# A change to a kernel

A Trainium2 kernel in Tile. Each change is traced through the code before it is run; then its result is given, and at the end why.

## The inputs

From the reference program:

~~~python
D_MODEL = 1024
BATCH = 1
SEQ = 512
DEPTH = 1
CHUNK = 64
Q_BLOCK = 128
N_MEM = 256
EPS = 1e-6
GLA_HEADS = 4
GLA_DK = D_MODEL // 16
GLA_DV = D_MODEL // 8
GLA_LOWRANK = 16
GLA_TAU = 16.0
FOX_HEADS = 8
FOX_DH = D_MODEL // 16
MEM_HEADS = 4
MEM_DH = D_MODEL // 8
D_FF = 4 * D_MODEL
N_BRANCH = 3
GLA_K = GLA_HEADS * GLA_DK
GLA_V = GLA_HEADS * GLA_DV
FOX_W = FOX_HEADS * FOX_DH
MEM_W = MEM_HEADS * MEM_DH
PROJ_SIZES = (GLA_K, GLA_K, GLA_V, GLA_V, GLA_LOWRANK, FOX_W, FOX_W, FOX_W, FOX_HEADS, MEM_W, N_BRANCH * D_MODEL)
D_IN = 2 * GLA_K + 2 * GLA_V + GLA_LOWRANK + 3 * FOX_W + FOX_HEADS + MEM_W + N_BRANCH * D_MODEL
kernel_name = "hybrid_gla_fox_memory_gated_block"
_drawn_inputs = setup_inputs
def setup_inputs(seed: int = 0) -> dict:
    key = jax.random.key(seed)
    ks = jax.random.split(key, 20)
    f32 = jnp.float32
    def nrm(k, shape, fan_in):
        return jax.random.normal(k, shape, f32) * (fan_in ** -0.5)
    def gain(k, shape):
        return 1.0 + 0.02 * jax.random.normal(k, shape, f32)
    L = DEPTH
    return {
        "x": jax.random.normal(ks[0], (BATCH, SEQ, D_MODEL), f32),
        "mem": jax.random.normal(ks[1], (BATCH, N_MEM, D_MODEL), f32),
        "g_mix": gain(ks[2], (L, D_MODEL)),
        "w_in": nrm(ks[3], (L, D_MODEL, D_IN), D_MODEL),
        "w_alpha_up": nrm(ks[4], (L, GLA_LOWRANK, GLA_K), GLA_LOWRANK),
        "b_alpha": 0.02 * jax.random.normal(ks[5], (L, GLA_K), f32),
        "b_forget": jax.random.uniform(ks[6], (L, FOX_HEADS), f32, 1.0, 5.0),
        "g_gla_head": gain(ks[7], (L, GLA_HEADS, GLA_DV)),
        "g_mem": gain(ks[8], (L, D_MODEL)),
        "w_mem_kv": nrm(ks[9], (L, D_MODEL, 2 * MEM_W), D_MODEL),
        "w_gla_o": nrm(ks[10], (L, GLA_V, D_MODEL), GLA_V),
        "w_fox_o": nrm(ks[11], (L, FOX_W, D_MODEL), FOX_W),
        "w_mem_o": nrm(ks[12], (L, MEM_W, D_MODEL), MEM_W),
        "w_out": nrm(ks[13], (L, D_MODEL, D_MODEL), D_MODEL),
        "g_ffn": gain(ks[14], (L, D_MODEL)),
        "w_ff1": nrm(ks[15], (L, D_MODEL, D_FF), D_MODEL),
        "w_ff2": nrm(ks[16], (L, D_FF, D_MODEL), D_FF),
        "g_final": gain(ks[17], (D_MODEL,)),
    }
def setup_inputs(seed=0):
    import zlib
    import numpy as np
    out = dict(_drawn_inputs(seed))
    spreads = {}
    factors = {'g_mix': 3.76,
     'b_alpha': 8.0,
     'g_gla_head': 23.076,
     'g_mem': 8.0,
     'g_ffn': 11.998,
     'g_final': 8.231}
    for name, (base, spread) in spreads.items():
        noise = np.random.default_rng([zlib.crc32(name.encode()), seed]).standard_normal(out[name].shape)
        drawn = base * np.exp(spread * noise) if base else spread * noise
        out[name] = __import__('jax').numpy.asarray(drawn.astype(out[name].dtype))
    for name, factor in factors.items():
        out[name] = (out[name] * factor).astype(out[name].dtype)
    return out
~~~

## The kernel

This version passes the check below. Parts that the changes do not touch are left out, as marked.

~~~python
from contextlib import ExitStack
from functools import partial
from itertools import chain, islice
import concourse.bass as bass
import concourse.tile as tile
from concourse import mybir
from concourse._compat import with_exitstack
F32 = mybir.dt.float32
F32R = mybir.dt.float32r
U8 = mybir.dt.uint8
BF16 = mybir.dt.bfloat16
AF = mybir.ActivationFunctionType
ALU = mybir.AluOpType
AX = mybir.AxisListType
P = 128
D = 1024
S = 512
M = 256
KT = D // P
NT = S // P
NF = 32
EPS = 1e-6
NEG = -1e30
LINE = 128
OFF = {"gq": 0, "gk": 256, "gv": 512, "gg": 1024, "ga": 1536, "fq": 1552, "fk": 2064,
       "fv": 2576, "ff": 3088, "mq": 3096, "gate_gla": 3608, "gate_fox": 4632, "gate_mem": 5656}
def chunk_list():
# ... lines 28 to 37 left out
    L += [("N", "w_in", 2 * j, OFF["gv"]) for j in range(4)]
    for n, c in (("gg", 4), ("mq", 4)):
        L += [("T", "w_in", OFF[n] + P * j) for j in range(c)]
    for g, o in (("gate_fox", "w_fox_o"), ("gate_mem", "w_mem_o"), ("gate_gla", "w_gla_o")):
        for j in range(KT):
            L.append(("T", "w_in", OFF[g] + P * j))
            if j % 2 == 0:
                L.append(("O", o, j // 2))
# ... lines 46 to 52 left out
def hybrid_block(ctx, tc, chunks, wst, xT, memT, xN, cols, gffn, gfin, wup, cst, out):
    nc = tc.nc
    PSUM = bass.MemoryType.PSUM
    index = {c: i for i, c in enumerate(chunks)}
    uid = [0]
    def nm(s):
        uid[0] += 1
        return f"{s}_{uid[0]}"
    cp = ctx.enter_context(tc.tile_pool(name="const", bufs=1))
    wp = ctx.enter_context(tc.tile_pool(name="weights", bufs=3))
    pmm = ctx.enter_context(tc.tile_pool(name="pmm", bufs=4, space=PSUM))
    pa = ctx.enter_context(tc.tile_pool(name="pa", bufs=4, space=PSUM))
    dram = ctx.enter_context(tc.tile_pool(name="dram", bufs=1, space=bass.MemoryType.DRAM))
    def pool(name, side=None, bufs=1):
        return tc.tile_pool(name=name, bufs=bufs, side=side, reuse_waits="tile")
    def mmt(shape=None):
        return pmm.tile(shape or [P, 512], F32, tag="mm", name=nm("mm"))
    def at_(shape=None):
# ... lines 71 to 83 stand in the diff
    tsum = {(n, q): dram.tile([2, P, 1024], F32, name=f"T{n}_{q}") for q in range(1, 4) for n in (1, 2, 3, 4)}
    def sum_ops():
        for q in range(1, 4):
            for n, src, add in ((1, "11", 0), (3, "12", 0), (1, "12", 1), (3, "22", 1), (2, 1, 0), (2, "22", 1), (4, 2, 0),
                                (4, "21", 1)):
                i = index["F", q, 0, src] if isinstance(src, str) else None
                yield tsum[n, q], tsum[src, q] if i is None else wst[i:i + 2], add
    sums = sum_ops()
    chunk_n = [0]
    def next_sum(after):
        chunk_n[0] += 1
        op = next(sums, None) if chunk_n[0] > 8 and chunk_n[0] % 2 else None
        if op is not None:
            to, src, add_ = op
            if add_:
                d = nc.gpsimd.dma_start(to, src, accum_op=ALU.add, max_dma_last_dim=8192)
            else:
                d = nc.gpsimd.dma_start(to, src)
# ... lines 102 to 108 left out
    def split_w(raw):
        hi = wp.tile([P, 1024], F32R, tag="hi", name=nm("whi"))
        lo = wp.tile([P, 1024], F32R, tag="lo", name=nm("wlo"))
        cast = nc.scalar.copy(hi, raw)
        nc.vector.tensor_tensor(lo, raw, f(hi), op=ALU.subtract)
# ... lines 114 to 118 left out
        nc.tensor.matmul(ps, lh, rh, start=start, stop=False)
        nc.tensor.matmul(ps, lh, rl, start=False, stop=False)
        nc.tensor.matmul(ps, ll, rh, start=False, stop=stop)
    def gT(key, rhi, rlo, evac, n=S):
        hi, lo = (t.rearrange("p (k c) -> p k c", k=KT) for t in (get_w(key) if isinstance(key[0], str) else key))
        ps = mmt()
# ... lines 125 to 129 left out
    def gN(keys, lhs, nt, mk, evac, tail=1, get=None):
        pss = [mk() for _ in range(nt)]
        n = len(keys)
        steps = [[j] for j in range(n - tail)] + [list(range(n - tail, n))]
        for js in steps:
            ws = {j: [t.rearrange("p (k c) -> p k c", k=2) for t in (get or get_w)(keys[j])] for j in js}
            for t in range(nt):
                for j in js:
                    for kk in range(2):
                        k = 2 * j + kk
                        a, b = lhs(k, slice(t * P, (t + 1) * P))
                        mm3(pss[t], a, b, ws[j][0][:, kk, :], ws[j][1][:, kk, :], k == 0, k == 2 * n - 1)
                        if k == 2 * n - 1:
                            evac(t, pss[t])
                        yield
    def run(*gens):
# ... lines 146 to 159 stand in the diff
    def split(hi, lo, src):
        nc.scalar.copy(hi, src)
        return nc.vector.tensor_tensor(lo, src, f(hi), op=ALU.subtract).ins
    def sq_cols(pool_, src, n, k, accs, pool_ks, tag):
        e = 1 if k in pool_ks else 0
        eng = nc.gpsimd if e else nc.vector
        if accs[e] is None:
            accs[e] = pool_.tile([P, n], F32, tag=f"{tag}_acc{e}", name=nm("acc"))
            nc.scalar.activation(accs[e], src[:, k, :], AF.Square)
        else:
            sq = pool_.tile([P, n], F32, tag=f"{tag}_sq{e}", name=nm("sq"), bufs=2)
            nc.scalar.activation(sq, src[:, k, :], AF.Square)
            eng.tensor_tensor(accs[e], accs[e], sq, op=ALU.add)
    def rms_cols(pool_, accs, n):
        accs = [a for a in accs if a is not None]
        ps = at_()
        for t in range(n // P):
            for i, a in enumerate(accs):
                nc.tensor.matmul(ps[:, t:t + 1], a[:, t * P:(t + 1) * P], ones[:, 0:1], start=i == 0, stop=i == len(accs) - 1)
        return rsqrt(pool_, ps[:, :n // P], 1.0 / D, n // P)
    def rsqrt(pool_, ss, inv, n):
        ms = pool_.tile([P, n], F32, tag="ms", name=nm("ms"), bufs=2)
        r = pool_.tile([P, n], F32, tag="rr", name=nm("rr"), bufs=2)
        nc.vector.tensor_scalar(ms, ss, inv, EPS, op0=ALU.mult, op1=ALU.add)
        nc.gpsimd.tensor_tensor(r, ms, mhalf[:, :n], op=ALU.pow)
        return r
    def bcast_rows(pool_, r, n, rb):
        ps = at_()
        for t in range(n // P):
            dg = pool_.tile([P, P], F32, tag="dg", name=nm("dg"), bufs=2)
            nc.scalar.mul(dg, ident, r[:, t:t + 1])
            nc.tensor.matmul(ps[:, t * P:(t + 1) * P], ones, dg, start=True, stop=True)
        nc.scalar.copy(rb, ps[:, :n])
# ... lines 193 to 196 left out
    uhi = up.tile([P, KT, S], F32R, tag="uhi", name="uhi")
    ulo = up.tile([P, KT, S], F32R, tag="ulo", name="ulo")
# ... lines 199 to 202 left out
    gkT = [gp.tile([P, S], F32, name=f"gkT{j}") for j in range(2)]
    gqT = [gp.tile([P, S], F32, name=f"gqT{j}") for j in range(2)]
    gv = gp.tile([P, NT, 512], F32, name="gv")
    sg = [gp.tile([P, S], F32, name=f"sg{j}") for j in range(4)]
    ofh = [ofp.tile([P, S], F32R, name=f"ofh{j}") for j in range(4)]
    ofl = [ofp.tile([P, S], F32R, name=f"ofl{j}") for j in range(4)]
# ... lines 209 to 212 left out
    with pool("front") as fp:
        rmb = gv[:, 0, 0:M]
        rxb = fp.tile([P, S], F32, name="rxb")
        memr = fp.tile([P, KT, M], F32, name="memr")
        xr = fp.tile([P, KT, S], F32, name="xr")
        pre = {}
        def lead(key, n, i):
            if key not in pre:
                late = index[key] > 2
                pre[key] = [(fp if late else wp).tile([P, 1024], F32, tag="lead" if late else "raw", name=nm("raw"),
                                                      bufs=2 if late else 3)]
                pre[key] += [wp.tile([P, 1024], F32R, tag=g, name=nm(g)) for g in ("hi", "lo")]
            sl = slice(i * 1024 // n, (i + 1) * 1024 // n)
            raw, hi, lo = (t[:, sl] for t in pre[key])
            nc.sync.dma_start(raw, wst[index[key]][:, sl])
            nc.scalar.copy(hi, raw)
            nc.vector.tensor_tensor(lo, raw, f(hi), op=ALU.subtract)
# ... lines 230 to 235 left out
        ps = at_()
        for _ in range(12):
            nc.tensor.matmul(ps, wz[:, :P], wz, start=True, stop=True)
        nc.scalar.activation(warm, warm, AF.Exp)
        nc.sync.dma_start(cols_s, cols)
        macc, xacc = [None, None], [None, None]
        for j in range(4):
            nc.sync.dma_start(memr[:, 2 * j:2 * j + 2], memT[:, 2 * j:2 * j + 2])
            for k in (2 * j, 2 * j + 1):
                nc.scalar.mul(mxh[:, k, :], memr[:, k, :], gmem[:, k:k + 1])
                nc.vector.scalar_tensor_tensor(mxl[:, k, :], memr[:, k, :], gmem[:, k:k + 1], f(mxh[:, k, :]),
                                               op0=ALU.mult, op1=ALU.subtract)
                if k == 2 * j:
# ... lines 249 to 262 stand in the diff
        get_plain = get_w
        def get_first(key):
            return pre[key][1:] if key in pre else get_plain(key)
        get_w = get_first
        UP = (2, 5)
        def mk_evac(h):
            raw = mk_raw(h)
            nc.vector.tensor_tensor(raw, raw, rmb, op=ALU.mult)
            split(mkh[:, h, :], mkl[:, h, :], raw)
        def mk_raw(h):
            return gkT[h // 2][:, (h % 2) * M:(h % 2) * M + M]
        def mk_proj(h):
            run(gT(("T", "w_mem_kv", P * h), mxh, mxl, lambda ps: nc.scalar.copy(mk_raw(h), ps[:, :M]), n=M))
            for k in (2 * h, 2 * h + 1):
                sq_cols(fp, xr, S, k, xacc, (1, 2, 3), "x")
                if k in UP:
                    nc.scalar.mul(xr[:, k, :], xr[:, k, :], gmix[:, k:k + 1])
        def mv_evac(t, ps):
            nc.scalar.mul(gqT[t], ps, rm[:, t:t + 1])
        mk_proj(0)
        mk_proj(1)
        rm = rms_cols(fp, macc, M)
# ... lines 285 to 291 stand in the diff
        rx = rms_cols(fp, xacc, S)
        for _ in range(5):
            next(mv)
        bcast_rows(fp, rx, S, rxb)
        for k in range(KT):
            ut = fp.tile([P, S], F32, tag="ut", name=nm("ut"), bufs=3)
            if k in UP:
                nc.gpsimd.tensor_tensor(ut, xr[:, k, :], rxb, op=ALU.mult)
            else:
                nc.vector.scalar_tensor_tensor(ut, xr[:, k, :], gmix[:, k:k + 1], rxb, op0=ALU.mult, op1=ALU.mult)
            u_end = split(uhi[:, k, :], ulo[:, k, :], ut)
        run(mv)
        get_w = get_plain
        def mem_split():
            for h in range(4):
                mk_evac(h)
            for t in range(2):
                split(mvh[:, t, :], mvl[:, t, :], gqT[t])
    with pool("fox") as xp:
        gaT = xp.tile([P, S], F32, tag="tt", name="gaT")
        def low_rank():
# ... lines 313 to 315 left out
            nc.scalar.copy(both, raw)
            low = slice(64, P)
            nc.vector.tensor_tensor(w3[:, :, low], raw3[:, :, low], f(w3[:, :, low]), op=ALU.subtract)
# ... lines 319 to 334 left out
        def decay_logs():
            for t in range(NT):
                z = at_()[:, :264]
# ... lines 338 to 343 left out
            nc.vector.tensor_tensor(lf, lf, ab[:, :, 256:], op=ALU.subtract)
            nc.vector.tensor_tensor(la, la, ab[:, :, :256], op=ALU.subtract)
        def decay_sums():
            ps = at_()
# ... lines 348 to 358 left out
        def decay_rows():
            psT = at_()
            nc.tensor.transpose(psT[:32, :P], Fc.rearrange("p t h -> p (t h)"), ident)
            nc.scalar.mul(nF, psT[:32, :P], -1.0)
            for t, (i, j) in enumerate(SLOTS):
                src = nF[8 * t:8 * t + 8, :]
                for b in (i, j):
                    if b is not None:
                        nc.scalar.dma_start(dF[:, b, :], src)
        V = xp.tile([P, NT, 8, 64], F32, name="V")
        PT = [xp.tile([P, 1280], F32, name=f"PT{e}") for e in range(2)]
        Pts = [[xp.tile([P, P * (i + 1)], F32, name=f"P{e}{i}") for i in range(NT)] for e in range(2)]
        QK = {}
        half = [slice(64 * e, 64 * e + 64) for e in range(2)]
        def fox_pair(j):
            Q, K = QK[j] = [[xp.tile([P, S], F32R, tag=f"{a}{b}", name=nm(a), bufs=2) for b in "hl"] for a in "QK"]
            def q_evac(ps):
                nc.scalar.mul(Q[0], ps, 0.125)
                nc.vector.scalar_tensor_tensor(Q[1], ps, 0.125, f(Q[0]), op0=ALU.mult, op1=ALU.subtract)
            yield from proj(OFF["fq"] + P * j, q_evac)
            yield from proj(OFF["fk"] + P * j, lambda ps: split(*K, ps))
        live = {}
        def fox_rows(j):
            live["F", j] = []
            for e in range(2):
                h = 2 * j + e
                F = xp.tile([P, 8, P], F32, tag="nFb", name=nm("nFb"), bufs=4)
                nc.scalar.dma_start(F[:, :7, :], dF[h:h + 1, :7, :].to_broadcast([P, 7, P]))
                diag = F[:, 2:8, :].rearrange("p (a b) c -> p a b c", a=2)[:, :, 0:2, :]
                m = cmask.rearrange("p (a b c) -> p a b c", a=1, b=1).to_broadcast([P, 2, 2, P])
                nc.gpsimd.tensor_tensor(diag, diag, m, op=ALU.add)
                live["F", j].append(F)
            live["s", j] = [[xp.tile([P, NT], F32, tag=f"{n}{e}", name=nm(n), bufs=2) for n in ("mx", "rs", "ri")]
                            for e in range(2)]
        def fox_scores(j, i):
            (qh, ql), (kh, kl) = QK[j]
            n = P * (i + 1)
            w = max(n, 256)
            sl = slice(i * P, (i + 1) * P)
            pss = [at_() for _ in range(2)]
            for a, (q, k) in enumerate(((qh, kh), (qh, kl), (ql, kh))):
                for e in range(2):
                    nc.tensor.matmul(pss[e][:, :w], q[half[e], sl], k[half[e], :w], start=a == 0, stop=a == 2)
            for e in range(2):
                F, Pt, ps = live["F", j][e], Pts[e][i], pss[e]
                mx, rs, ri = live["s", j][e]
                shape = "p (a b c) -> p a b c"
                if i == 3:
                    x, y, z = F.rearrange("p (a b) c -> p a b c", a=2)[:, :, 0:2, :],                         ps.rearrange(shape, a=2, b=2), Pt.rearrange(shape, a=2, b=2)
                elif i == 1:
                    x, y, z = F[:, 0:6, :].rearrange("p (a b) c -> p a b c", a=2)[:, :, 0, :],                         ps[:, :n].rearrange("p (a c) -> p a c", a=2), Pt.rearrange("p (a c) -> p a c", a=2)
                else:
                    x = F[:, 0:3, :] if i else F[:, 6:7, :]
                    x, y, z = x.rearrange("p a c -> p (a c)"), ps[:, :n], Pt
                nc.vector.tensor_tensor_reduce(out=z, in0=y, in1=x, scale=-1.0, scalar=3e38,
                                               op0=ALU.add, op1=ALU.min, accum_out=mx[:, i:i + 1])
                nc.scalar.activation(Pt, Pt, AF.Exp, bias=mx[:, i:i + 1], scale=-1.0, accum_out=rs[:, i:i + 1])
            for e in range(2):
# ... lines 417 to 435 stand in the diff
                for e in range(2):
                    nc.tensor.matmul(po[half[e], kt * P:], V[:, kt, 2 * j + e, :], PT[e][:, c0:c0 + S - kt * P],
                                     start=kt == 0, stop=kt == 3, skip_group_check=True)
            split(ofh[j], ofl[j], po)
        def v_evac(t, ps):
            nc.scalar.copy(V[:, t, :, :].rearrange("p h d -> p (h d)"), ps)
        def gla_q(j):
            return proj(OFF["gq"] + P * j, lambda ps: nc.scalar.mul(gqT[j], ps, 0.125))
        def gla_k(j):
            return proj(OFF["gk"] + P * j, lambda ps: nc.scalar.copy(gkT[j], ps))
        def gla_g(j):
            def evac(ps):
                tt = xp.tile([P, S], F32, tag="tt", name=nm("tt"))
                nc.scalar.activation(tt, ps, AF.Tanh, scale=0.5)
                nc.vector.scalar_tensor_tensor(sg[j], tt, 1.0, ps, op0=ALU.add, op1=ALU.mult)
                nc.vector.tensor_scalar(sg[j], sg[j], ghead[:, j:j + 1], 0.5, op0=ALU.mult, op1=ALU.mult)
# ... lines 452 to 454 left out
        pair = fox_pair(0)
        with tc.issue_after(u_end):
            next(pair)
            mem_split()
        run(pair)
        decay_logs()
        fv = v_chunks(OFF["fv"], v_evac)
        run(islice(fv, 14))
        decay_sums()
        run(islice(fv, 2))
        decay_rows()
# ... lines 466 to 486 stand in the diff
    edge.tile([P, 112], F32, name="edge_pad")
    mp = mst.enter_context(pool("merge", side="right"))
    acc = [mp.tile([P, S], F32, name=f"acc{j}") for j in range(KT)]
    ogp = mst.enter_context(pool("ogla", side="right"))
    ogh = [ogp.tile([P, S], F32R, name=f"ogh{j}") for j in range(4)]
    ogl = [ogp.tile([P, S], F32R, name=f"ogl{j}") for j in range(4)]
    omst = ExitStack()
    omp = omst.enter_context(pool("omem", side="right"))
    omh = [omp.tile([P, S], F32R, name=f"omh{j}") for j in range(4)]
    oml = [omp.tile([P, S], F32R, name=f"oml{j}") for j in range(4)]
    def branch(gate, wo, oh, ol, n, last=None):
        cur = {}
        def gate_evac(ps):
            cur["th"] = th = mp.tile([P, S], F32, tag="th", name=nm("th"))
            nc.scalar.activation(th, ps, AF.Tanh, scale=0.5)
        for j in range(KT):
            yield from gT(("T", "w_in", OFF[gate] + P * j), uhi, ulo, gate_evac)
            th = cur["th"]
            if j % 2 == 0:
                ow = [t.rearrange("p (j k c) -> p j k c", j=2, k=4) for t in get_w(("O", wo, j // 2))]
            py = mmt()
            for k in range(4):
                mm3(py, ow[0][:, j % 2, k, :], ow[1][:, j % 2, k, :], oh[k], ol[k], k == 0, k == 3)
                if k < 3:
                    yield
            if n == 0:
                nc.vector.scalar_tensor_tensor(acc[j], th, 1.0, py, op0=ALU.add, op1=ALU.mult)
            else:
                nc.vector.scalar_tensor_tensor(th, th, 1.0, py, op0=ALU.add, op1=ALU.mult)
                nc.gpsimd.tensor_tensor(acc[j], acc[j], th, op=ALU.add)
            if last is not None:
                h, l = last
                nc.scalar.mul(h[:, j, :], acc[j], 0.5)
                nc.vector.scalar_tensor_tensor(l[:, j, :], acc[j], 0.5, f(h[:, j, :]), op0=ALU.mult, op1=ALU.subtract)
            yield
    with pool("mematt") as ap:
        sc = float(P) ** -0.5
        st = {}
        def mem_q(h):
            def evac(ps):
                st["q", h] = [ap.tile([P, S], F32R, tag=g, name=nm(g), bufs=2) for g in ("qh", "ql")]
                split(*st["q", h], ps)
            return proj(OFF["mq"] + P * h, evac)
        def mem_scores(h):
            qh, ql = st["q", h]
            mx = ap.tile([P, NT], F32, tag="mx", name=nm("mx"), bufs=2)
            rs = ap.tile([P, NT], F32, tag="rs", name=nm("rs"), bufs=2)
            ri = ap.tile([P, NT], F32, tag="ri", name=nm("ri"), bufs=2)
            if h == 0:
                ap.tile([P, LINE - 48], F32, name="stat_pad")
            Pm = st["p", h] = ap.tile([P, NT, M], F32, tag="Pm", name=nm("Pm"), bufs=2)
            for g in range(2):
                ps = at_([P, 2, M])
                for i in range(2):
                    sl = slice((2 * g + i) * P, (2 * g + i + 1) * P)
                    mm3(ps[:, i, :], qh[:, sl], ql[:, sl], mkh[:, h, :], mkl[:, h, :], True, True)
                m2 = mx[:, 2 * g:2 * g + 2]
                nc.vector.tensor_reduce(m2, ps, axis=AX.X, op=ALU.max)
                nc.vector.tensor_scalar(m2, m2, -sc, None, op0=ALU.mult)
# ... lines 546 to 550 left out
            for t in range(NT):
                nc.vector.tensor_scalar(Pm[:, t, :], Pm[:, t, :], ri[:, t:t + 1], None, op0=ALU.mult)
        def mem_turn(h):
            Pm = st["p", h]
            ph, pl = st["t", h] = [ap.tile([P, 2, S], F32R, tag=g, name=nm(g), bufs=1) for g in ("ph", "pl")]
            for m in range(2):
                pt = at_()
                for t in range(NT):
                    nc.tensor.transpose(pt[:, t * P:(t + 1) * P], Pm[:, t, m * P:(m + 1) * P], ident)
                split(ph[:, m, :], pl[:, m, :], pt)
        def mem_values(h):
            ph, pl = st["t", h]
            po = at_()
            for m in range(2):
                sl = slice(h * P, (h + 1) * P)
                mm3(po, mvh[:, m, sl], mvl[:, m, sl], ph[:, m, :], pl[:, m, :], m == 0, m == 1)
            split(omh[h], oml[h], po)
        run(mem_q(0))
        steps = []
        for h in range(6):
# ... lines 571 to 619 stand in the diff
                    for e in range(2):
                        h = 2 * j + e
                        nc.tensor.matmul(pv[o][half[e], t, :], kdT[half[o], t, half[e]], gv[half[o], t, h * P:(h + 1) * P],
                                         start=True, stop=True)
            nc.vector.tensor_copy(prev[:, 1, :], pv[0][:, 0, :])
# ... lines 625 to 664 stand in the diff
            on = gs["o", h]
# ... lines 666 to 681 stand in the diff
    hN = [hp.tile([P, D], F32, name=f"h{t}") for t in range(NT)]
    hss = small(hp, 2 * NT, "hss").rearrange("p (t c) -> p t c", c=2)
    gf = hp.tile([P, D], F32, tag="gf", name="gf")
    nc.sync.dma_start(gf, gffn)
    def sumsq(sq, src, t, c, n):
        nc.scalar.activation(sq, src[:, 512 * c:512 * c + 512], AF.Square, accum_out=hss[:, t, n:n + 1])
        if n == 0:
            nc.vector.tensor_scalar(hss[:, t, 0:1], hss[:, t, 0:1], 1.0 / D, EPS, op0=ALU.mult, op1=ALU.add)
    def rms_tile(pool_, t):
        ms = pool_.tile([P, 1], F32, tag="ms", name=nm("ms"), bufs=2)
        r = pool_.tile([P, 1], F32, tag="rr", name=nm("rr"), bufs=2)
        nc.vector.tensor_scalar(ms, hss[:, t, 1:2], 1.0 / D, hss[:, t, 0:1], op0=ALU.mult, op1=ALU.add)
        nc.gpsimd.tensor_tensor(r, ms, mhalf[:, :1], op=ALU.pow)
        return r
    u2 = [up.tile([P, 4, 4, 256], F32R, tag=g, name=n) for g, n in (("uhi", "u2h"), ("ulo", "u2l"))]
    with pool("outp") as op_:
        mh = op_.tile([P, KT, S], F32R, name="mh")
        ml = op_.tile([P, KT, S], F32R, name="ml")
        for t in range(NT):
            nc.sync.dma_start(hN[t], xN[t * P:(t + 1) * P, :])
        run(branch("gate_gla", "w_gla_o", ogh, ogl, 2, last=(mh, ml)))
# ... lines 703 to 706 left out
        def res_evac(c):
            def go(t, ps):
                cs = slice(512 * c, 512 * c + 512)
                nc.vector.tensor_tensor(hN[t][:, cs], hN[t][:, cs], ps, op=ALU.add)
                sumsq(op_.tile([P, 512], F32, tag="hsq", name=nm("hsq"), bufs=2), hN[t], t, c, c)
                if c == 1:
                    r = rms_tile(op_, t)
                    un[t] = op_.tile([P, D], F32, tag="un", name=nm("un"), bufs=2)
                    for g in range(2):
                        gs_ = slice(512 * g, 512 * g + 512)
                        nc.vector.scalar_tensor_tensor(un[t][:, gs_], hN[t][:, gs_], r, gf[:, gs_], op0=ALU.mult, op1=ALU.mult)
            return go
        un = {}
        def own_w(key):
            hi, lo = (op_.tile([P, 1024], F32R, tag=g, name=nm(g), bufs=4) for g in ("fhi", "flo"))
# ... lines 722 to 725 left out
        run(gN([("N", "w_out", 2 * j, 0) for j in range(4)], of(mh, ml), NT, at_, res_evac(0)))
        c1 = gN([("N", "w_out", 2 * j, 512) for j in range(4)], of(mh, ml), NT, mmt, res_evac(1), tail=4, get=out_w)
        run(islice(c1, 24))
        ws = [[t.rearrange("p (k c) -> p k c", k=KT) for t in own_w(("T", "w_ff1", P * j))] for j in range(2)]
        def u2_turn(t):
            for g in range(2):
                pt = at_([P, 4, P])
                for k in range(4):
                    nc.tensor.transpose(pt[:, k, :], un[t][:, (4 * g + k) * P:(4 * g + k + 1) * P], ident)
                sl = slice(t % 2 * P, t % 2 * P + P)
                last = split(*(x[:, 2 * g + t // 2, :, sl] for x in u2), pt)
                nc.scalar.copy(plain[t // 2, g].rearrange("p (k t) -> p k t", k=4)[:, :, sl], pt)
            return last
        first = [mmt() for _ in ws]
        def half(j, i, ks=range(KT)):
            sl = slice(256 * i, 256 * i + 256)
            for k in ks:
                mm3(first[j][:, sl], ws[j][0][:, k, :], ws[j][1][:, k, :], *(x[:, 2 * (k // 4) + i, k % 4, :] for x in u2),
                    k == 0, k == KT - 1)
        u2_turn(0)
        run(islice(c1, 5))
        u2_turn(1)
        run(c1)
        u2_turn(2)
        half(0, 0)
        half(1, 0, range(4))
        norm_end = u2_turn(3)
        half(1, 0, range(4, KT))
        half(0, 1)
        half(1, 1)
    ORDER = (1, 2, 5, 6, 3, 7, 4)
    with pool("ff") as yp:
# ... lines 758 to 765 left out
            return yp.tile([P, S], F32, tag="sq", name=nm("sq"), bufs=2)
        def sub(to, x, y):
            nc.vector.tensor_tensor(to, x, y, op=ALU.subtract)
        def add(to, x, op=ALU.add):
# ... lines 770 to 790 left out
        def plain_evac(j, ps):
            i, a, to = j // 4, j % 4 // 2, od if j % 2 else ev
            sq = scratch()
# ... lines 794 to 799 left out
        def plain_tile(j):
# ... lines 801 to 808 left out
            to = ps.rearrange("p (h t) -> p h t", h=2)
# ... lines 810 to 813 left out
        def u2_sums():
# ... lines 815 to 818 left out
            for k in range(2):
                sl = slice(512 * k, 512 * k + 512)
# ... lines 821 to 928 left out
        def factor(q, n, i):
            if n in (2, 3):
                return ring(wst[index["B", q, i, {2: "21", 3: "22"}[n]]])
            to, x = {1: (b11, None), 5: (b11, "12"), 6: (b11, "22"), 7: (b12, "22"), 4: (b11, "21")}[n]
            if x is not None:
                send(to[i], wst[index["B", q, i, x]])
            return split_b(to[i])
        def second_product(q):
            for at, n in enumerate(ORDER):
                keep = n in (1, 5)
                if not keep:
                    ps = [mmt() for _ in range(2)]
                else:
                    ps = held.setdefault(n, [at_() for _ in range(2)] if q == 0 else None)
                end = q == NQ - 1 and n == ORDER[-1]
                for js in ([[0, 1]] if end else [[0], [1]]):
                    w = {i: [x.rearrange("p (k c) -> p k c", k=2) for x in factor(q, n, i)] for i in js}
                    for t in range(2):
                        for i in js:
                            for k in range(2):
                                sl = slice(256 * k + t * P, 256 * k + t * P + P)
                                mm3(ps[t], ch[i][:, LEFT[n], sl], cl[i][:, LEFT[n], sl], w[i][0][:, k, :], w[i][1][:, k, :],
                                    i == k == 0 and not (keep and q), i == k == 1 and (not keep or q == NQ - 1))
                        if js[-1] == 1 and not (keep and q < NQ - 1):
# ... lines 953 to 971 left out
        for q in range(1, NQ):
            first_product(q, 0)
            load_blocks(q)
            if q == NQ - 1:
                gl = hp.tile([P, D], F32, tag="gf", name="gl")
                nc.sync.dma_start(gl, gfin)
                for t in range(2):
                    add(C(1, 0, t), R7[t])
                    add(C(1, 1, t), R7[t], ALU.subtract)
            first_product(q, 1)
            second_product(q)
def layout(inputs):
    import numpy as np
    W = {n: np.asarray(inputs[n])[0] for n in ("w_in", "w_mem_kv", "w_gla_o", "w_fox_o", "w_mem_o", "w_out", "w_ff1", "w_ff2")}
    x = np.asarray(inputs["x"])[0]
    mem = np.asarray(inputs["mem"])[0]
    chunks = chunk_list()
    wst = np.zeros((len(chunks), P, 1024), np.float32)
    for i, c in enumerate(chunks):
# ... lines 991 to 994 left out
        elif c[0] == "B":
            _, q, h, (kh, ch) = c
            j = 8 * q + 4 * h + int(kh) - 1
            cs = slice(512 * (int(ch) - 1), 512 * int(ch))
            for n in range(2):
                wst[i, :, 512 * n:512 * n + 512] = W["w_ff2"][(j + 2 * n) * P:(j + 2 * n + 1) * P, cs]
        elif c[0] == "F":
            _, q, h, (kh, ch) = c
            ks = slice(512 * (int(kh) - 1), 512 * int(kh))
# ... lines 1004 to 1007 left out
        elif c[0] == "O":
            wst[i] = W[c[1]][:, 256 * c[2]:256 * c[2] + 256].reshape(4, P, 2, P).transpose(1, 2, 0, 3).reshape(P, -1)
        else:
            g = wst[i].reshape(P, KT, P)
            g[:, :, 0:16] = W["w_in"][:, OFF["ga"]:OFF["ga"] + 16].reshape(KT, P, 16).transpose(1, 0, 2)
            g[:, :, 32:40] = W["w_in"][:, OFF["ff"]:OFF["ff"] + 8].reshape(KT, P, 8).transpose(1, 0, 2)
# ... lines 1014 to 1020 stand in the diff
    cols[48, 20] = 1.0
    wup = np.zeros((P, 264), np.float32)
    for o in (0, 64):
        wup[o:o + 16, 0:256] = np.asarray(inputs["w_alpha_up"])[0]
        wup[o + 32:o + 40, 256:264] = np.eye(8, dtype=np.float32)
    wup[48, 0:256] = np.asarray(inputs["b_alpha"])[0]
    wup[48, 256:264] = np.asarray(inputs["b_forget"])[0]
# ... lines 1028 to 1042 stand in the diff
        "gfin": np.ascontiguousarray(np.broadcast_to(np.asarray(inputs["g_final"]), (P, D))),
        "wup": wup, "cst": cst,
    }
    return chunks, arrays
def build(chunks, arrays):
    import concourse.bacc as bacc
    nc = bacc.Bacc("TRN2", target_bir_lowering=False, num_devices=1)
    args = [nc.dram_tensor(f"in_{n}_dram", a.shape, mybir.dt.from_np(a.dtype), kind="ExternalInput").ap()
            for n, a in arrays.items()]
    out = nc.dram_tensor("out_0_dram", (S, D), F32, kind="ExternalOutput").ap()
# ... lines 1053 to 1056 left out
def kernel(**inputs):
# ... lines 1058 to 1061 left out
    return r.results[0]["out_0_dram"].reshape(1, S, D)
~~~

## The check

Each version is built for the chip and then run in the instruction-level simulator with its race detector on. The run must end, and the outputs must be finite and agree with the reference within bounds. A version can fail by a data race, a semaphore race, a deadlock, NaN or inf, wrong values, a read of memory that it has not written, or a refusal by the build. The simulator fills memory that was never written with NaN and refuses most reads of bytes that still belong to an earlier tile. Tile gives a tile its slot at its first write; tiles of one tag take their slots in the order in which the code first writes them, while other ready work may be reordered; a deadlock over slots is found when the kernel is built.

## Change 1, to the kernel above

~~~diff
--- before.py
+++ after.py
@@ -71,13 +71,13 @@
         return pa.tile(shape or [P, 512], F32, tag="a", name=nm("a"))
     def f(ap):
         return ap.bitcast(F32)
-    cst_s = cp.tile([P, 7 * P + 8], F32, name="cst_s")
-    cols_s = cp.tile([P, 24], F32, name="cols_s")
-    msk_s = cp.tile([P, 2, P], U8, name="msk_s")
+    cst_s = cp.tile([P, 6 * P], F32, name="cst_s")
+    cols_s = cp.tile([P, 32], F32, name="cols_s")
+    msk_s = cp.tile([P, 256], U8, name="msk_s")[:, :64]
     wup_s = cp.tile([P, 264], F32, name="wup_s")
     ident, ones, tri, tri64 = (cst_s[:, i * P:(i + 1) * P] for i in range(4))
-    cmask = cst_s[:, 6 * P:7 * P]
-    mhalf = cst_s[:, 7 * P:7 * P + 8]
+    cmask = cst_s[:, 4 * P:5 * P]
+    mhalf = cst_s[:, 5 * P + 64:6 * P]
     gmix, gmem, ghead, ones_row = cols_s[:, 0:8], cols_s[:, 8:16], cols_s[:, 16:20], cols_s[:, 20:21]
     def small(pool_, n, tag, name=None, bufs=1):
         return pool_.tile([P, LINE], F32, tag=tag, name=name or nm(tag), bufs=bufs)[:, :n]
@@ -146,14 +146,12 @@
         for g in gens:
             for _ in g:
                 pass
-    def weave(steps, units, *gens):
+    def weave(steps, *gens):
         fill = chain(*gens)
-        done = 0
-        for i, st in enumerate(steps):
-            st()
-            due = units * (i + 1) // len(steps)
-            while done < due and next(fill, fill) is not fill:
-                done += 1
+        for units, *fns in steps:
+            for st in fns:
+                st()
+            run(islice(fill, units))
         run(fill)
     def of(hi, lo):
         return lambda k, sl: (hi[:, k, sl], lo[:, k, sl])
@@ -249,14 +247,14 @@
                     lead(chunks[0], 4, j)
         lead(chunks[1], 1, 0)
         nc.sync.dma_start(cst_s[:, :2 * P], cst[:, :2 * P])
-        nc.sync.dma_start(cst_s[:, 7 * P:], cst[:, 7 * P:])
+        nc.sync.dma_start(cst_s[:, 5 * P:], cst[:, 5 * P:])
         lead(chunks[2], 1, 0)
         for j in range(4):
             nc.sync.dma_start(xr[:, 2 * j:2 * j + 2], xT[:, 2 * j:2 * j + 2])
             if j == 1:
                 lead(chunks[3], 1, 0)
         lead(chunks[4], 1, 0)
-        nc.sync.dma_start(cst_s[:, 2 * P:7 * P], cst[:, 2 * P:7 * P])
+        nc.sync.dma_start(cst_s[:, 2 * P:5 * P], cst[:, 2 * P:5 * P])
         nc.sync.dma_start(wup_s, wup)
         for k in range(KT):
             sq_cols(fp, memr, M, k, macc, range(KT), "m")
@@ -285,7 +283,7 @@
         mk_proj(2)
         bcast_rows(fp, rm, M, rmb)
         mk_proj(3)
-        nc.vector.tensor_copy(msk_s.rearrange("p a b -> p (a b)"), cst_s[:, 4 * P:6 * P])
+        nc.vector.tensor_copy(msk_s, cst_s[:, 5 * P:5 * P + 64])
         mv = gN([("N", "w_mem_kv", 2 * j, 512) for j in range(4)], of(mxh, mxl), 2, mmt, mv_evac)
         for _ in range(2):
             next(mv)
@@ -417,19 +415,22 @@
                 mx, rs, ri = live["s", j][e]
                 nc.vector.reciprocal(ri[:, i:i + 1], rs[:, i:i + 1])
                 nc.vector.tensor_scalar(Pts[e][i], Pts[e][i], ri[:, i:i + 1], None, op0=ALU.mult)
-        def fox_turn(e):
-            Ps, pt = Pts[e], PT[e]
-            b0, b1, b2 = at_(), at_(), at_()
-            for i in range(NT):
-                nc.tensor.transpose(b0[:, i * P:(i + 1) * P], Ps[i][:, 0:P], ident)
-            nc.scalar.copy(pt[:, 0:512], b0)
-            for i in range(1, NT):
-                nc.tensor.transpose(b1[:, (i - 1) * P:i * P], Ps[i][:, P:2 * P], ident)
-            nc.tensor.transpose(b1[:, 3 * P:], Ps[3][:, 3 * P:], ident)
-            nc.vector.tensor_copy(pt[:, 512:1024], b1)
-            for i in range(2, NT):
-                nc.tensor.transpose(b2[:, (i - 2) * P:(i - 1) * P], Ps[i][:, 2 * P:3 * P], ident)
-            nc.scalar.copy(pt[:, 1024:1280], b2[:, :256])
+        def fox_turn():
+            for e in range(2):
+                Ps, pt = Pts[e], PT[e]
+                b0, b1 = at_(), at_()
+                for i in range(NT):
+                    nc.tensor.transpose(b0[:, i * P:(i + 1) * P], Ps[i][:, 0:P], ident)
+                nc.scalar.copy(pt[:, 0:512], b0)
+                for i in range(1, NT):
+                    nc.tensor.transpose(b1[:, (i - 1) * P:i * P], Ps[i][:, P:2 * P], ident)
+                nc.tensor.transpose(b1[:, 3 * P:], Ps[3][:, 3 * P:], ident)
+                nc.vector.tensor_copy(pt[:, 512:1024], b1)
+            b2 = at_()
+            for e in range(2):
+                for i in range(2, NT):
+                    nc.tensor.transpose(b2[:, (2 * e + i - 2) * P:(2 * e + i - 1) * P], Pts[e][i][:, 2 * P:3 * P], ident)
+                nc.scalar.copy(PT[e][:, 1024:1280], b2[:, 256 * e:256 * e + 256])
         def fox_values(j):
             po = at_()
             for kt, c0 in enumerate((0, 512, 1024, 896)):
@@ -466,21 +467,20 @@
         run(fv)
         run(fox_pair(1))
         gvg = v_chunks(OFF["gv"], lambda t, ps: nc.scalar.copy(gv[:, t, :], ps))
-        def step(fn, *a):
-            if fn is fox_scores:
-                for i in a[1:]:
-                    fn(a[0], i)
-                if a[1] == 2 and a[0] < 3:
-                    fox_rows(a[0] + 1)
-            else:
-                fn(*a)
+        def scores(j, i):
+            fox_scores(j, i)
+            fox_scores(j, i + 1)
+            if i and j < 3:
+                fox_rows(j + 1)
+        fox_rows(0)
         steps = []
-        for j in range(5):
-            for fn, *a in ((fox_turn, 0), (fox_turn, 1), (fox_scores, j, 0, 1), (fox_scores, j, 2, 3), (fox_values, j - 1)):
-                if (j < 4) if fn is fox_scores else (j > 0):
-                    steps.append(partial(step, fn, *a))
-        fox_rows(0)
-        weave(steps, 128, gla_k(0), gla_k(1), gla_q(0), gla_q(1), fox_pair(2), fox_pair(3), gvg,
+        for j in range(4):
+            if j:
+                steps.append((9, fox_turn))
+            steps.append((9, partial(scores, j, 0)))
+            steps.append((14, partial(scores, j, 2)) + ((partial(fox_values, j - 1),) if j else ()))
+        steps += [(9, fox_turn), (0, partial(fox_values, 3))]
+        weave(steps, gla_k(0), gla_k(1), gla_q(0), gla_q(1), fox_pair(2), fox_pair(3), gvg,
               *[gla_g(j) for j in range(4)])
     mst = ExitStack()
     edge = mst.enter_context(pool("edge", side="right"))
@@ -571,49 +571,40 @@
             for fn, i in ((mem_values, h - 2), (mem_turn, h - 1), (lambda i: run(mem_q(i)), h + 1), (mem_scores, h)):
                 if 0 <= i < 4:
                     steps.append(partial(fn, i))
-        weave(steps, 96, branch("gate_fox", "w_fox_o", ofh, ofl, 0))
+        weave([(6, st) for st in steps], branch("gate_fox", "w_fox_o", ofh, ofl, 0))
     kvst.close()
     ofst.close()
     with pool("gla") as lp:
         NC = 8
-        qpos, qneg = (lp.tile([P, S], F32, name=n) for n in ("qpos", "qneg"))
-        kdT = lp.tile([P, NT, P], F32, name="kdT")
         half = [slice(64 * e, 64 * e + 64) for e in range(2)]
         gs = {}
         def decays(j):
             pb = at_()
             for t in range(NT):
                 nc.tensor.matmul(pb[:, t * P:(t + 1) * P], la[:, t, j * P:(j + 1) * P], tri64, start=True, stop=True)
-            ep = lp.tile([P, S], F32, tag="ep", name=nm("ep"))
-            en = lp.tile([P, S], F32, tag="en", name=nm("en"))
-            bl = small(lp, NC, "bl").rearrange("p (c o) -> p c o", o=1)
-            dec = small(lp, NC, "dec")
-            ek = lp.tile([P, NC, 64], F32, tag="ek", name=nm("ek"))
-            pb3 = pb.rearrange("p (c t) -> p c t", c=NC)
+            ep, en, ek, kn, kp = (lp.tile([P, S], F32, name=f"{n}{j}") for n in ("ep", "en", "ek", "kn", "kp"))
+            bl = small(lp, NC, f"bl{j}").rearrange("p (c o) -> p c o", o=1)
+            dec = small(lp, NC, f"dec{j}")
+            ek3, pb3 = (x.rearrange("p (c t) -> p c t", c=NC) for x in (ek, pb))
             nc.vector.tensor_copy(bl, pb3[:, :, 63:64])
-            nc.vector.tensor_tensor(ek, pb3, bl.to_broadcast([P, NC, 64]), op=ALU.subtract)
+            nc.vector.tensor_tensor(ek3, pb3, bl.to_broadcast([P, NC, 64]), op=ALU.subtract)
             nc.scalar.activation(ep, pb, AF.Exp)
             nc.scalar.activation(en, pb, AF.Exp, scale=-1.0)
             nc.scalar.activation(ek, ek, AF.Exp, scale=-1.0)
             nc.scalar.activation(dec, bl.rearrange("p c o -> p (c o)"), AF.Exp)
-            kn = lp.tile([P, S], F32, tag="kn", name=nm("kn"))
-            kp = lp.tile([P, S], F32, tag="kp", name=nm("kp"))
-            kd = lp.tile([P, S], F32, tag="kd", name=nm("kd"))
-            nc.vector.tensor_tensor(kd, gkT[j], ek.rearrange("p c t -> p (c t)"), op=ALU.mult)
-            nc.vector.tensor_tensor(kn, gkT[j], en, op=ALU.mult)
-            nc.vector.tensor_tensor(kp, gkT[j], ep, op=ALU.mult)
-            nc.vector.tensor_tensor(qpos, gqT[j], ep, op=ALU.mult)
-            nc.vector.tensor_tensor(qneg, gqT[j], en, op=ALU.mult)
-            gs["d", j] = dec, kn, kp, kd
+            for to, x, y in ((ek, gkT, ek), (kn, gkT, en), (kp, gkT, ep), (ep, gqT, ep), (en, gqT, en)):
+                nc.vector.tensor_tensor(to, x[j], y, op=ALU.mult)
+            gs["d", j] = dec, ek, ((kn, ep), (kp, en))
         def key_turn(j):
-            kd = gs["d", j][3]
+            kd = gs["d", j][1]
             pk = at_([P, NT, P])
             for t in range(NT):
                 nc.tensor.transpose(pk[:, t, :], kd[:, t * P:(t + 1) * P], ident)
-            nc.scalar.copy(kdT, pk)
+            gs["k", j] = lp.tile([P, NT, P], F32, name=f"kdT{j}")
+            nc.scalar.copy(gs["k", j], pk)
         def states(j):
-            dec = gs["d", j][0]
-            prev = gs["s", j] = lp.tile([P, NC, P], F32, tag="prev", name=nm("prev"))
+            dec, kdT = gs["d", j][0], gs["k", j]
+            prev = gs["s", j] = lp.tile([P, NC, P], F32, name=f"prev{j}")
             pv = [at_([P, 4, P]) for _ in range(2)]
             for t in range(NT):
                 for o in range(2):
@@ -625,40 +616,44 @@
             for c in range(1, NC - 1):
                 nc.vector.scalar_tensor_tensor(prev[:, c + 1, :], prev[:, c, :], dec[:, c:c + 1], pv[c % 2][:, c // 2, :],
                                                op0=ALU.mult, op1=ALU.add)
-        def gla_scores(j, m):
-            _, kn, kp, _ = gs["d", j]
-            kk, qq = ((kn, qpos), (kp, qneg))[m]
-            if m == 0:
-                gs["a", j] = [lp.tile([P, NT, P], F32, tag="at", name=nm("at"), bufs=2) for _ in range(2)]
-                for at in gs["a", j]:
-                    nc.gpsimd.memset(at, 0.0)
-            ps = [at_([P, NT, P]) for _ in range(2)]
+        def gla_scores(j):
+            at = gs["a", j] = lp.tile([P, 2, NT, 64], F32, name=f"at{j}")
+            ps = [at_([P, 2, NT, 64]) for _ in range(2)]
+            for m, (kk, qq) in enumerate(gs["d", j][2]):
+                for t in range(NT):
+                    for o in range(2):
+                        sl = slice(t * P + 64 * o, t * P + 64 * o + 64)
+                        for e in range(2):
+                            nc.tensor.matmul(ps[e][half[o], m, t, :], kk[half[e], sl], qq[half[e], sl], start=True, stop=True)
+            for e in range(2):
+                nc.scalar.copy(at[:, e], ps[e][:, 0])
+                nc.vector.copy_predicated(at[:, e], msk_s.rearrange("p (a c) -> p a c", a=1).to_broadcast([P, NT, 64]),
+                                          ps[e][:, 1])
+        def gla_intra(j):
+            at = gs["a", j]
+            pos = gs["p", j] = [at_([P, NT, P]) for _ in range(2)]
             for t in range(NT):
-                sl = slice(t * P, (t + 1) * P)
                 for e in range(2):
-                    nc.tensor.matmul(ps[e][:, t, :], kk[half[e], sl], qq[half[e], sl], start=True, stop=True)
-            for e in range(2):
-                nc.vector.copy_predicated(gs["a", j][e], msk_s[:, m:m + 1, :].to_broadcast([P, NT, P]), ps[e])
+                    h = 2 * j + e
+                    for o in range(2):
+                        nc.tensor.matmul(pos[e][half[o], t, :], at[half[o], e, t, :], gv[half[o], t, h * P:(h + 1) * P],
+                                         start=t == 0, stop=t == 0, skip_group_check=True)
+            for po in pos:
+                nc.scalar.copy(lp.tile([P, NT, 1], F32, tag="seen", name=nm("seen"), bufs=2), po[:, :, 0:1])
         def gla_values(j):
-            ats, prev = gs["a", j], gs["s", j]
-            pos = [at_([P, NT, P]) for _ in range(2)]
-            for e in range(2):
-                h = 2 * j + e
-                for t in range(NT):
-                    nc.tensor.matmul(pos[e][:, t, :], ats[e][:, t, :], gv[:, t, h * P:(h + 1) * P], start=t == 0, stop=t == 0,
-                                     skip_group_check=True)
+            prev, qpos, pos = gs["s", j], gs["d", j][2][0][1], gs["p", j]
             for c in range(1, NC):
                 for e in range(2):
                     nc.tensor.matmul(pos[e][half[c % 2], c // 2, :], qpos[half[e], 64 * c:64 * c + 64], prev[half[e], c, :],
                                      start=False, stop=True, skip_group_check=True)
             for e in range(2):
                 h, po = 2 * j + e, pos[e]
-                sq = lp.tile([P, NT, P], F32, tag="sq", name=nm("sq"))
+                sq = lp.tile([P, NT, P], F32, tag="sq", name=nm("sq"), bufs=2)
                 ss = lp.tile([P, NT], F32, tag="ss", name=nm("ss"), bufs=2)
                 nc.scalar.activation(sq, po, AF.Square)
                 nc.vector.tensor_reduce(ss, sq, axis=AX.X, op=ALU.add)
                 r = rsqrt(lp, ss, 1.0 / P, NT)
-                on = gs["o", h] = lp.tile([P, NT, P], F32, tag="on", name=nm("on"), bufs=2)
+                on = gs["o", h] = lp.tile([P, NT, P], F32, name=f"on{h}")
                 for t in range(NT):
                     nc.vector.tensor_scalar(on[:, t, :], po[:, t, :], r[:, t:t + 1], None, op0=ALU.mult)
         def gla_turn(h):
@@ -666,16 +661,14 @@
             pt = at_()
             for t in range(NT):
                 nc.tensor.transpose(pt[:, t * P:(t + 1) * P], on[:, t, :], ident)
-            og = lp.tile([P, S], F32, tag="og", name=nm("og"))
+            og = lp.tile([P, S], F32, tag="og", name=nm("og"), bufs=2)
             nc.vector.tensor_tensor(og, pt, sg[h], op=ALU.mult)
             split(ogh[h], ogl[h], og)
-        def idle(_):
-            pass
-        steps = [partial(fn, *i) for fn, *i in (
-            (decays, 0), (idle, 0), (idle, 0), (key_turn, 0), (gla_scores, 0, 0), (states, 0), (gla_scores, 0, 1), (idle, 0),
-            (gla_values, 0), (decays, 1), (gla_turn, 0), (gla_turn, 1), (key_turn, 1), (gla_scores, 1, 0), (states, 1),
-            (gla_scores, 1, 1), (idle, 0), (gla_values, 1), (gla_turn, 2), (gla_turn, 3))]
-        weave(steps, 96, branch("gate_mem", "w_mem_o", omh, oml, 1))
+        def call(units, fn, *js):
+            return (units, *(partial(fn, j) for j in js))
+        steps = [call(20, decays, 0, 1), call(0, key_turn, 0), call(8, gla_scores, 0), call(0, key_turn, 1), call(8, gla_scores, 1),
+                 call(12, states, 0, 1), call(4, gla_intra, 0, 1), call(22, gla_values, 0, 1), call(0, gla_turn, *range(4))]
+        weave(steps, branch("gate_mem", "w_mem_o", omh, oml, 1))
     gst.close()
     omst.close()
     hp = ctx.enter_context(pool("h"))
@@ -1014,7 +1007,7 @@
             g[:, :, 64:] = g[:, :, :64]
     def tl(a):
         return np.ascontiguousarray(a.T.reshape(KT, P, -1).transpose(1, 0, 2))
-    cols = np.zeros((P, 24), np.float32)
+    cols = np.zeros((P, 32), np.float32)
     cols[:, 0:8] = np.asarray(inputs["g_mix"])[0].reshape(KT, P).T
     cols[:, 8:16] = np.asarray(inputs["g_mem"])[0].reshape(KT, P).T
     cols[:, 16:20] = np.asarray(inputs["g_gla_head"])[0].T
@@ -1028,15 +1021,14 @@
     s = np.arange(P)[:, None]
     t = np.arange(P)[None, :]
     same = (s // 64) == (t // 64)
-    cst = np.zeros((P, 7 * P + 8), np.float32)
+    cst = np.zeros((P, 6 * P), np.float32)
     cst[:, 0:P] = np.eye(P)
     cst[:, P:2 * P] = 1.0
     cst[:, 2 * P:3 * P] = s <= t
     cst[:, 3 * P:4 * P] = np.where(same & (s <= t), 1.0 / 16.0, 0.0)
-    cst[:, 4 * P:5 * P] = same & (s <= t)
-    cst[:, 5 * P:6 * P] = same & (s > t)
-    cst[:, 6 * P:7 * P] = np.where(t > s, NEG, 0.0)
-    cst[:, 7 * P:7 * P + 8] = -0.5
+    cst[:, 4 * P:5 * P] = np.where(t > s, NEG, 0.0)
+    cst[:, 5 * P:5 * P + 64] = s % 64 > t[:, :64]
+    cst[:, 5 * P + 64:] = -0.5
     arrays = {
         "wst": wst, "xT": tl(x), "memT": tl(mem), "xN": np.ascontiguousarray(x), "cols": cols,
         "gffn": np.ascontiguousarray(np.broadcast_to(np.asarray(inputs["g_ffn"])[0], (P, D))),
~~~

### Trace

1. Hunks in order.
- Constants: `cst_s` becomes 768 columns, `cols_s` 32, `msk_s` a [P,64] view; `cmask` and `mhalf` move.
- `weave`: each step carries its own unit count and several functions.
- The two `cst_s` DMAs get new ranges.
- The mask copy reads columns 640:704.
- `fox_turn` handles both heads with five PSUM tiles of tag "a" (pool `pa`, bufs=4); `b2` is shared.
- Fox step list: new unit counts; `fox_values(j-1)` joins the `scores(j,2)` step.
- Memory attention: 6 units per step.
- GLA: per-pair named tiles, in-place products, 64x64 score blocks, new `gla_intra`, new tags "seen", `sq` and `og` with bufs=2.
- GLA step list: both pairs run in the same step.
- `layout`: `cols` and `cst` rebuilt.

2. Constants. The DMAs write 0:256, 640:768 and 256:640, which covers all 768 columns. `cmask` is 512:640 on host and chip; `mhalf` is 704:768, set to -0.5. Host `cols` is [P,32] zeros, DMA'd whole. The mask `s % 64 > t[:, :64]` is [128,64] at 640:704, matching `msk_s`. All columns have a writer before the read.

3. Fox fill counts. Does a consumer precede its producer? Each `proj` is taken as 8 units: the old total 128 = 32 (gla k, q) + 32 (pairs 2, 3) + 32 (`gvg`) + 32 (`gla_g`). The yields of `gT` are left out. Pair 2 completes at unit 48, pair 3 at 64. Units pulled: j=0 gives 9+14 = 23; j=1 gives 9+9+14, total 55; the j=2 turn brings 64 before `scores(2,0)`. Pair 2 is ready (48 ≤ 64), and pair 3 is ready long before `scores(3,0)` at 96.
Q/K tags have bufs=2. Pair 2's Q evacuation comes at unit 40 and needs pair 0's slot, last read in `scores(0,2)`, issued at unit 9. Pair 3's Q evacuation comes at unit 56 and needs pair 1's slot, last read in `scores(1,2)`, issued at unit 41. Both writes follow the last readers in code order.

4. Fox data order. `fox_turn` for pair j-1 reads `Pts` before `scores(j,0)` rewrites them. `fox_values(j-1)` reads `PT` before the next `fox_turn`. In `fox_turn` each of the five "a" tiles is copied out right after its transposes, so the fifth takes the first one's slot after `nc.scalar.copy(pt[:, 0:512], b0)`. `b2` columns: e=0 writes 0:128 and 128:256, e=1 writes 256:384 and 384:512; the copies read 0:256 and 256:512. ScalarE reads the bank that TensorE writes next; Tile serialises two engines on one bank of a tile. Closed.

5. Memory attention has 4+4+3+4 = 15 steps; 90 units, and `run(fill)` drains the last 6.

6. `decays`. The order is ek·k, kn from `en`, kp from `ep`, then `ep` and `en` overwritten with q products. `kn` and `kp` read the decay factors before the overwrite. The tuple pairs (kn, qpos) and (kp, qneg), as before. `qpos = gs["d", j][2][0][1]` is `ep`, which is correct.

7. `gla_scores`. `ps[e]` is [P,2,4,64] = 512 fp32, one bank. The row tile is `half[e]` and each e has its own PSUM tile, so no bank gets two row tiles; the `half[o]` outputs are column tiles. Every matmul has `start=True` and nothing accumulates. The scalar copy fills `at[:, e]` wholly, so the removed memset is not needed. The predicate is true for key > query and selects m=1, the old `same & (s > t)` case. Values agree.

8. `gla_intra`, row tiles. The matmul is `pos[e][half[o], t, :]` from `at[half[o], e, t, :]` and `gv[half[o], ...]`. With o innermost, row tile 0 and row tile 64 write the same PSUM tile back to back. The Trainium skill, "PSUM — Partial Sum Buffer", quotes AWS that different row tiles cannot access one bank at the same time; the measured collision is for one bank and quadrant. Here o=0 writes partitions 0-63 and o=1 writes 64-127, different quadrants, which the same page measures as clean between engines. Whether the checker judges by bank or by quadrant cannot be settled from the code; this remains a possible conflict.

9. Written-bits in `pos`. `start=t == 0` clears the bank on the quadrants of each half, then sets columns 0:128. For t=1..3 the bits are clear, so the matmuls overwrite and set them. In `gla_values`, c=1 adds into partitions 64-127, t=0; c=2 into 0-63, t=1; c=7 into 64-127, t=3. All add onto set bits. Chunk 0 gets no state term, and `prev[:, 0]` is never read.

10. Row tile change in `gla_values`. For e=0, c=1 the row tile is 0 and the output is partitions 64-127, which `gla_intra` wrote from row tile 64: the same bank and quadrant. The "seen" copy reads `po[:, :, 0:1]` on ScalarE after the intra matmuls, over all partitions. The later TensorE writes must wait for that read under the same-bank rule, so a semaphore chain separates the two row tiles. That line closes the suspicion.

11. Slots of tag "a". `decays` 0 and 1 take two tiles, read out within the step. `key_turn` takes one, `gla_scores` two, each released by its own copies. `states(0)` and `states(1)` take 2+2 = 4, released by the `prev` chain, whose inputs `dec` and `kdT` exist already. `gla_intra(0)` and `gla_intra(1)` then hold all four slots until `gla_values`. Does anything in between need a fifth? The four fill units come from `branch`, which uses `mmt()` only, and `gla_values` calls `rsqrt`, which uses SBUF. `gla_turn(0)` takes a slot after the `on` scaling frees it. No cycle forms. "seen" has two slots for four write-only tiles, each freed after its write.

12. SBUF of pool "gla", per partition. Old: qpos, qneg, kdT, ep, en, ek, kn, kp, kd 18 KiB, prev 4, at 4, sq 2, on 4, og 2, bl and dec 1: about 35 KiB. New: ten decay tiles 20, kdT 4, prev 8, at 4, sq 4, on 8, og 4, bl and dec 2: about 54 KiB. Growth is about 19 KiB. Live beside it from printed lines: weights 36, uhi and ulo 32, gp at least 24, acc 16 plus th 2, ogla 16, omem 16, constants about 4.5, so about 147 + 54 = 201 KiB, plus `la` (about 4 KiB). The allocation lines 193-196 and 199-202 are left out, so the exact total cannot be formed. The Trainium skill, "SBUF — State Buffer", gives about 208 KiB usable. The estimate of about 205 KiB fits, narrowly.

13. Weighing. No fault is certain. Two risks stay open: the two row tiles in one bank in step 8, and the space margin in step 12. The riskiest new access is the accumulation into `pos` from a different row tile, closed by the "seen" copy `nc.scalar.copy(..., po[:, :, 0:1])`. The forecast is a pass; a bank conflict is the likeliest failure otherwise.

Verdict before the run: it passes the check (chance of passing: 66 in 100).

### Result

The version passed the check. It also gave the right result on a Trainium2 chip.

## Why change 1 passed

A near version failed with a data race:

~~~text
PsumBankConflict: PSUM bank conflict (core 0): PE WRITE(a_457_3120) and the earlier PE WRITE(a_457_3120) both use PSUM bank 4, partitions 64-95, and nothing orders them: the earlier instruction is PE instruction #1749 and engine PE is only synchronized with PE instructions through #1699. PSUM collision: two Tensor Engine matmuls from different row tiles (stationary operands at SBUF partitions 64 and 0, tiling mode 64x64) write the same PSUM bank quadrant (partitions 64-127 and 64-127) without ordering. The PE array runs different row tiles of one tiling mode concurrently; on trn2 this is NRT error 1004 (PSUM_COLLISION) at 4 or more fp32 columns per matmul and silently wrong sums at 1-2 colum [cut]
~~~

From that version to this one:

~~~diff
--- before.py
+++ after.py
@@ -639,4 +639,6 @@
                         nc.tensor.matmul(pos[e][half[o], t, :], at[half[o], e, t, :], gv[half[o], t, h * P:(h + 1) * P],
                                          start=t == 0, stop=t == 0, skip_group_check=True)
+            for po in pos:
+                nc.scalar.copy(lp.tile([P, NT, 1], F32, tag="seen", name=nm("seen"), bufs=2), po[:, :, 0:1])
         def gla_values(j):
             prev, qpos, pos = gs["s", j], gs["d", j][2][0][1], gs["p", j]
~~~

The weakest place is the PSUM tile `pos[e]`, written first in `gla_intra` and accumulated into in `gla_values`. In `gla_intra` the o=1 matmul takes `at[half[o], e, t, :]` from partition 64 and writes partitions 64-127. In `gla_values`, for e=0 and c=1, `qpos[half[e], 64 * c:64 * c + 64]` starts at partition 0 and writes `pos[e][half[c % 2], c // 2, :]`, partitions 64-127 of the same bank.

The rule comes from the near version's message: two matmuls from different row tiles of one tiling mode must not write one bank quadrant unordered. The Trainium skill, "PSUM — Partial Sum Buffer", reports the same measurement per bank and quadrant; its AWS quote is wider and names the whole bank. The message gives stationary partitions 64 and 0 and outputs 64-127 twice, which fits this pair; it names only `a_457_3120`, but the repair reads only the `pos` tiles, and in them both row tiles write partitions 64-127 only where o=1 of `gla_intra` meets an odd c of `gla_values` with e=0.

The near version lacks the "seen" copy of `po[:, :, 0:1]`. That ScalarE read spans all 128 partitions, waits for the intra matmuls, and the later TensorE writes to the bank wait for it. The kernel before the change needed no such read: its intra matmul took `ats[e][:, t, :]` over all 128 partitions, and each `pos[e]` had one 64-row tile in the state matmuls.

The trace in hindsight. No step that the verdict rests on is found false. Step 1 is wrong in one detail: in the GLA step list `key_turn` and `gla_scores` take each pair in a step of its own; only `decays`, `states`, `gla_intra`, `gla_values` and `gla_turn` run both pairs in one step, and step 11 counts slots in the right order. Step 10 decided it: it named the row-tile change on partitions 64-127 and the "seen" copy, the one difference from the near version.

Step 8's doubt is settled for the checker: the passing version keeps o=0 and o=1 in one bank on different quadrants, and the message speaks of the bank quadrant. The chip run was right with those lines. Step 12's doubt is settled too: the build found space.

Step 3 rested on the left-out yields of `gT`, inferred as 8 per projection; its counts 23, 55, 64 and 96 recompute. Step 12 rested on left-out allocations and a guessed size for `la`.

To carry over. When 64-row matmuls accumulate into a PSUM tile that an earlier group wrote, list the stationary start partition and the output partitions of each matmul. Where two row tiles of one tiling mode meet on one bank quadrant, find what orders them, as here the "seen" copy on ScalarE does.
